# A change to a kernel

A Trainium2 kernel in raw Bass. Each change is traced through the code before it is run; then its result is given, and at the end why.

## The inputs

From the reference program:

~~~python
D_MODEL = 1024
BATCH = 1
SEQ = 256
DEPTH = 2
EPS = 1e-6
HEAD_DIM = 64
ATT_HEADS = 4
ATT_WIDTH = ATT_HEADS * HEAD_DIM
DILATED_PATTERNS = ((128, 1), (512, 4), (2048, 16))
ATT_BLOCK = 128
REL_BUCKETS = 32
REL_MAX_DISTANCE = 2048
GLA_HEADS = 4
GLA_DK = 64
GLA_DV = 128
GLA_RANK = 16
GLA_TAU = 16.0
GLA_CHUNK = 64
CONV_CH = 256
CONV_WIDTH = 3
MIX_WIDTH = ATT_WIDTH + GLA_HEADS * GLA_DV + CONV_CH
SPLIT_SIZES = (ATT_WIDTH, ATT_WIDTH, ATT_WIDTH,
               GLA_HEADS * GLA_DK, GLA_HEADS * GLA_DK,
               GLA_HEADS * GLA_DV, GLA_HEADS * GLA_DV,
               GLA_RANK,
               CONV_CH, CONV_CH, CONV_CH)
IN_COLS = 3 * ATT_WIDTH + 2 * GLA_HEADS * GLA_DK + 2 * GLA_HEADS * GLA_DV + GLA_RANK + 3 * CONV_CH
FFN_DENSE = 2816
N_EXPERTS = 8
TOP_K = 2
FFN_EXPERT = 3584
N_DENSE = (DEPTH + 1) // 2
N_MOE = DEPTH // 2
kernel_name = "hybrid_dilated_gla_shortconv_moe"
_drawn_inputs = setup_inputs
def setup_inputs(seed: int = 0) -> dict:
    key = jax.random.key(seed)
    ks = jax.random.split(key, 20)
    f32 = jnp.float32
    def nrm(k, shape, fan_in):
        return jax.random.normal(k, shape, f32) * fan_in ** -0.5
    def gain(k, shape):
        return 1.0 + 0.02 * jax.random.normal(k, shape, f32)
    return {
        "x": jax.random.normal(ks[0], (BATCH, SEQ, D_MODEL), f32),
        "w_mix_in": nrm(ks[1], (DEPTH, D_MODEL, IN_COLS), D_MODEL),
        "w_mix_out": nrm(ks[2], (DEPTH, MIX_WIDTH, D_MODEL), MIX_WIDTH),
        "g_mix": gain(ks[3], (DEPTH, D_MODEL)),
        "rel_bias": 0.2 * jax.random.normal(ks[4], (REL_BUCKETS, ATT_HEADS), f32),
        "gla_w_gate": nrm(ks[5], (DEPTH, GLA_RANK, GLA_HEADS * GLA_DK), GLA_RANK),
        "gla_b_gate": 0.1 * jax.random.normal(ks[6], (DEPTH, GLA_HEADS * GLA_DK), f32),
        "gla_g_norm": gain(ks[7], (DEPTH, GLA_DV)),
        "conv_w": nrm(ks[8], (DEPTH, CONV_WIDTH, CONV_CH), CONV_WIDTH),
        "g_ffn": gain(ks[9], (DEPTH, D_MODEL)),
        "ffn_w1": nrm(ks[10], (N_DENSE, D_MODEL, FFN_DENSE), D_MODEL),
        "ffn_w3": nrm(ks[11], (N_DENSE, D_MODEL, FFN_DENSE), D_MODEL),
        "ffn_w2": nrm(ks[12], (N_DENSE, FFN_DENSE, D_MODEL), FFN_DENSE),
        "moe_router": nrm(ks[13], (N_MOE, D_MODEL, N_EXPERTS), D_MODEL),
        "moe_w1": nrm(ks[14], (N_MOE, N_EXPERTS, D_MODEL, FFN_EXPERT), D_MODEL),
        "moe_w3": nrm(ks[15], (N_MOE, N_EXPERTS, D_MODEL, FFN_EXPERT), D_MODEL),
        "moe_w2": nrm(ks[16], (N_MOE, N_EXPERTS, FFN_EXPERT, D_MODEL), FFN_EXPERT),
        "g_final": gain(ks[17], (D_MODEL,)),
    }
def setup_inputs(seed=0):
    import zlib
    import numpy as np
    out = dict(_drawn_inputs(seed))
    spreads = {}
    factors = {}
    for name, (base, spread) in spreads.items():
        noise = np.random.default_rng([zlib.crc32(name.encode()), seed]).standard_normal(out[name].shape)
        drawn = base * np.exp(spread * noise) if base else spread * noise
        out[name] = __import__('jax').numpy.asarray(drawn.astype(out[name].dtype))
    for name, factor in factors.items():
        out[name] = (out[name] * factor).astype(out[name].dtype)
    return out
~~~

## The kernel

This version passes the check below. Parts that the changes do not touch are left out, as marked.

~~~python
from contextlib import ExitStack
import numpy as np
import concourse.bass as bass
from concourse import mybir
F32 = mybir.dt.float32
F32R = mybir.dt.float32r
I32 = mybir.dt.int32
U8 = mybir.dt.uint8
ALU = mybir.AluOpType
ACT = mybir.ActivationFunctionType
AX = mybir.AxisListType.X
ds = bass.ds
P = 128
D = 1024
SEQ = 256
NT = SEQ // P
# ... lines 17 to 24 left out
EXPERTS = 8
# ... lines 26 to 28 left out
BLOCK = 2048
LEVELS = 7
GROUPS = 3
CAP = 32 * GROUPS
SWEEPS = -(-SEQ // CAP)
QUARTER = [256, 256, 256, 128]
STEPS = len(QUARTER)
RING = 14
PER_EXPERT = 42
# ... lines 38 to 61 left out
SLOTS = 6
# ... lines 63 to 66 left out
K_COLS = K_LEV + 9 * P
# ... lines 68 to 72 left out
def raw_plan():
    slot, use, before, count, last = {}, {}, {}, [0] * SLOTS, [None] * SLOTS
# ... lines 75 to 79 left out
        use[n], last[s] = count[s], n
# ... lines 81 to 108 left out
def trunk(nc, x_in, w_mix_in, w_mix_out, g_mix, rel_bias, gla_w_gate, gla_b_gate, gla_g_norm, conv_w,
# ... lines 110 to 113 left out
    with ctx:
        at = [(nc.sbuf_base + 31) // 32 * 32]
        def place(name, cols, dt=F32, offset=None):
            size = 1 if dt == U8 else 4
            where = at[0] if offset is None else offset
            t = nc.alloc_sbuf_tensor_at(name, [P, cols], dt, offset=where)
            if offset is None:
                at[0] += (cols * size + 31) // 32 * 32
            return t
# ... lines 123 to 128 left out
        h_at = at[0]
# ... lines 130 to 133 left out
        consts = place("consts", K_COLS - 9 * P)
# ... lines 135 to 166 left out
        pT = place("pT", 1536, offset=base["qT"])
        mixed = [place(f"mixed{i}", 512, offset=base["bias0"] + 2048 * i) for i in range(3)]
        decays = [decay, place("decay_b", 512, offset=base["bias0"] + 2048 * 3)]
        log_hi = place("log_hi", 512, F32R, offset=cross_at)
        setup_sums = place("setup_sums", 9 * P, offset=base["qT"])
        go = place("go", 1024, offset=base["bias0"] + 4 * 2048)
        z_a = place("z_a", 512, offset=base["bias0"] + 4 * 2048 + 3 * 2048 + 4 * 2048)
        z_b = place("z_b", 512, offset=base["bias0"] + 4 * 2048 + 3 * 2048 + 5 * 2048)
        log_a = place("log_a", 512, offset=base["bias0"] + 4 * 2048 + 3 * 2048 + 5 * 2048)
        setup_hot = place("setup_hot", 512, offset=base["bias0"] + 4 * 2048)
        setup_rel = place("setup_rel", 8, offset=base["bias0"] + 5 * 2048)
        setup_bias = place("setup_bias", 512, offset=base["bias0"] + 4 * 2048 + 3 * 2048)
        warm = place("warm", 512, F32R, offset=base["bias0"] + 9 * 2048)
        setup_masks = place("setup_masks", LEVELS * P, I32, offset=base["bias0"] + 4 * 2048 + 3 * 2048 + 4 * 2048)
        setup_router = place("setup_router", 64, offset=base["bias0"] + 5 * 2048 + 256)
# ... lines 182 to 187 left out
        dense_end = at[0]
        at[0] = ffn_arena
        xe_all = place("xe_all", EXPERTS * KD * CAP)
        xe = place("xe", KD * CAP)
        gate_at = at[0]
        gate = [place(f"gate{i}", GROUPS * 256) for i in range(2)]
# ... lines 194 to 200 stand in the diff
        ring_at = [raw_at, raw_at + 8192, raw_at + 2 * 8192]
        ring_at += [w_at[i % 2] + 8192 * (1 + i // 2) for i in range(10)] + [w_at[0]]
        ring = [place(f"ring{i}", BLOCK, offset=ring_at[i]) for i in range(RING)]
        diag = place("diag", EXPERTS * SEQ, F32R, offset=w_at[1])
        place_rows = place("place_rows", EXPERTS * SEQ, offset=w_at[1])
        assert max(mix_end, dense_end, moe_end) <= nc.sbuf_usable_end, (mix_end, dense_end, moe_end)
        xn_hi = place("xn_hi", NT * D, F32R, offset=f_at)
        xn_lo = place("xn_lo", NT * D, F32R, offset=f_at + 4 * NT * D)
# ... lines 209 to 219 left out
        small2 = nc.alloc_sbuf_tensor_at("small2", [P, 64], F32, offset=max(mix_end, dense_end, moe_end))
        assert max(mix_end, dense_end, moe_end) + 64 * 4 + 512 + 64 <= nc.sbuf_usable_end
        gates, place1, most = small2[:, 0:16], small2[:, 16:32], small2[:, 48:49]
        most_int = nc.alloc_sbuf_tensor_at("most_int", [P, 8], I32, offset=max(mix_end, dense_end, moe_end) + 256)
        ones = nc.alloc_sbuf_tensor_at("ones", [P, P], F32, offset=max(mix_end, dense_end, moe_end) + 288)
        psum = ctx.enter_context(nc.psum_tensor("psum", [P, 8 * 512], F32))
        bank = [psum[:, 512 * i:512 * (i + 1)] for i in range(8)]
        bias_dram = nc.dram_tensor("bias_by_distance", [P, NH * 512], F32).ap()
        bias_once = nc.dram_tensor("bias_once", [NH, 512], F32).ap()
        def sem(name):
            return ctx.enter_context(nc.semaphore(name))
        raw_full = [sem(f"raw_full{i}") for i in range(SLOTS)]
        hi_ready, lo_ready, block_used = sem("hi_ready"), sem("lo_ready"), sem("block_used")
        raw_first, hi_first, lo_first = sem("raw_first"), sem("hi_first"), sem("lo_first")
        bias_spread = sem("bias_spread")
        warm_set, g_ps = sem("warm_set"), sem("g_ps")
        x_loaded = [sem(f"x_loaded{t}") for t in range(NT)]
        consts_loaded, tables_loaded, params_loaded = sem("consts_loaded"), sem("tables_loaded"), sem("params_loaded")
        hot_loaded, first_gains, gains_loaded = sem("hot_loaded"), sem("first_gains"), sem("gains_loaded")
        gate_loaded = sem("gate_loaded")
        bias_ps, bias_sb, bias_stored, bias_loaded = (sem(n) for n in ("bias_ps", "bias_sb", "bias_stored", "bias_loaded"))
        ones_set, power_set, router_split = sem("ones_set"), sem("power_set"), sem("router_split")
        masks_set, c_ps, c_sb, sums_set = sem("masks_set"), sem("c_ps"), sem("c_sb"), sem("sums_set")
        x_ready, squares, means, roots, h_ready = (sem(n) for n in ("x_ready", "squares", "means", "roots", "h_ready"))
        hT_ps, hT_hi, hT_ready = sem("hT_ps"), sem("hT_hi"), sem("hT_ready")
        q_ps, glr_ps, gq_ps, z_ps = (sem(n) for n in ("q_ps", "glr_ps", "gq_ps", "z_ps"))
        qk_sb, glr_sb, cin_sb, gqk_sb, av_sb, ln_sb = (sem(n) for n in ("qk_sb", "glr_sb", "cin_sb", "gqk_sb", "av_sb", "ln_sb"))
        log_ready, log_cast, log_split = sem("log_ready"), sem("log_cast"), sem("log_split")
        e_ps, decay_sb, level_sb, s_ps, s_sb = (sem(n) for n in ("e_ps", "decay_sb", "level_sb", "s_ps", "s_sb"))
        att_ps, logits_sb, top_sb, exp_sb, prob_ready = (sem(n) for n in ("att_ps", "logits_sb", "top_sb", "exp_sb", "prob_ready"))
        pT_ps, pT_sb, atto_ps = sem("pT_ps"), sem("pT_sb"), sem("atto_ps")
        gv_ps, gv_sb, gr_ps, gr_sb, gr_silu = (sem(n) for n in ("gv_ps", "gv_sb", "gr_ps", "gr_sb", "gr_silu"))
        conv_sb, o_ps, sq8_sb, ms8_sb, rs8_sb, go_sb, go_ps, out_ps = (
            sem(n) for n in ("conv_sb", "o_ps", "sq8_sb", "ms8_sb", "rs8_sb", "go_sb", "go_ps", "out_ps"))
        mix_hi, mix_ready = sem("mix_hi"), sem("mix_ready")
        h1_ps, h3_ps, silu_sb, g_ready, gT_ps, gT_h, gT_ready, y_ps = (
            sem(n) for n in ("h1_ps", "h3_ps", "silu_sb", "g_ready", "gT_ps", "gT_h", "gT_ready", "y_ps"))
        logit_ps, gdiff_sb, gexp_sb, chosen_sb, place_ps, place_sb, count_sb, xn_h, xn_ready = (
            sem(n) for n in ("logit_ps", "gdiff_sb", "gexp_sb", "chosen_sb", "place_ps", "place_sb", "count_sb", "xn_h", "xn_ready"))
        moe_full = [sem(f"moe_full{i}") for i in range(RING)]
        moe_used, e_silu, e_g, e_gT_ps, e_gT = (sem(n) for n in ("moe_used", "e_silu", "e_g", "e_gT_ps", "e_gT"))
# ... lines 261 to 266 stand in the diff
        stored = sem("stored")
        def ident():
            return consts[:, K_ID:K_ID + P]
        def until_now():
            return sums[:, (LEVELS + 1) * P:(LEVELS + 2) * P].bitcast(F32)
        def halves(tile_, i):
            return tile_.rearrange("p (n two h) -> p n two h", two=2, h=1 << i)
        def level_banks(n):
            o = 512 * (4, 2)[n % 2]
            return psum[:, o:o + 1024]
        def quarter(f, j, t):
            return f[:, 4 * j * SEQ:4 * (j + 1) * SEQ].rearrange("p (k s) -> p k s", k=4)[:, :, t * P:(t + 1) * P]
        def four(b):
            return b[:].rearrange("p (k s) -> p k s", k=4)
# ... lines 281 to 286 stand in the diff
        def by_group(tile_, width):
            return tile_.rearrange("p (g c) -> p g c", g=GROUPS)[:, :, 0:width]
        def gathered_into(half, k):
            o = half * 4 * KD * CAP
            return xe_all[:, o:o + 4 * KD * CAP].rearrange("p (e c) -> p e c", e=4)[:, :, k * CAP:(k + 1) * CAP]
        def gathered_from(k):
            return bank[k][:, 0:4 * CAP].rearrange("p (e c) -> p e c", e=4)
# ... lines 294 to 300 left out
        def _(sp):
            def fill(n, src, rows, cols, turn=0, per=0, uses=0):
# ... lines 303 to 305 left out
                until = None if before is None else sp.lower_val(per * turn + before + 1)
                load = sp.dma_start(dst, src)
                if until is not None:
                    load.wait_op(lo_ready, until, "sem-ge")
# ... lines 310 to 312 left out
            def mixer(l):
                b = BASE[l]
                w = ktiles(w_mix_in[l])
                for i, (c, nc_, k, nk) in enumerate(MIX_IN):
                    if l == 0 and i == 0:
                        sp.dma_start(raw[raw_slot[0]][:, 0:4 * nc_].rearrange("p (k c) -> p k c", k=4),
                                     w[:, 0:4, c:c + nc_]).then_inc(raw_first, 16)
                        sp.dma_start(raw[raw_slot[0]][:, 4 * nc_:8 * nc_].rearrange("p (k c) -> p k c", k=4),
                                     w[:, 4:8, c:c + nc_]).then_inc(raw_full[raw_slot[0]], 16)
                        continue
                    if l == 0 and i == 3:
                        sp.dma_start(setup_sums[:], consts_in[:, K_LEV:]).then_inc(tables_loaded, 16)
                        sp.dma_start(consts[:, P:], consts_in[:, P:K_LEV]).then_inc(tables_loaded, 16)
                    fill(b + i, w[:, k:k + nk, c:c + nc_], nk, nc_)
                wo = w_mix_out[l]
                for i, r in enumerate(OUT_ROWS):
                    fill(b + N_IN + i, ktiles(wo[r:r + 2 * P, :]), 2, D)
            def dense_chunk(c, turn):
                n = DENSE0 + 6 * c
                cols = ds(turn * FC + c * FC, FC)
                for i, w in enumerate((ffn_w1, ffn_w3)):
                    for k in range(2):
                        if c == 0 and i == 1 and k == 1:
                            sp.wait_ge(mix_ready, 4)
# ... lines 337 to 340 left out
            def free_slot(f, turn):
                slot = f % RING
                if f < RING and slot < RAW_FIXED:
                    sp.wait_ge(lo_ready, MOE0 - RAW_FIXED + slot + 1)
                elif f < RING:
                    sp.wait_ge(block_used, MOE0 - SLOTS + 1 + (slot - RAW_FIXED) // 2)
                return ring[slot], sp.lower_val(PER_EXPERT * turn + (f + 1))
            def load_up(f, e, turn, j, some=None):
                nk = 1 if j < STEPS - 1 else 2
                cols = 4 * QUARTER[j]
                for b in some or range(KD // nk):
                    to, until = free_slot(f + b, turn)
                    to = to[:].rearrange("p (k i c) -> p k i c", k=nk, i=2)
                    for i, w in enumerate((moe_w1, moe_w3)):
                        src = w[0].rearrange("e (k p) c -> p e k c", p=P)
                        src = src[:, ds(turn + e, 1), nk * b:nk * (b + 1), 1024 * j:1024 * j + cols]
                        sp.dma_start(to[:, :, i, :], src.rearrange("p e k c -> p (e k) c")
                                     ).wait_op(moe_used, until, "sem-ge").then_inc(moe_full[(f + b) % RING], 16)
            def load_down(f, e, turn, j):
                w = moe_w2[0].rearrange("e (k p) c -> p e k c", p=P)
                for b in range(4 if j < STEPS - 1 else 2):
                    to, until = free_slot(f + b, turn)
                    for i in range(2):
                        k = 8 * j + 2 * b + i
                        sp.dma_start(to[:, D * i:D * (i + 1)], w[:, ds(turn + e, 1), k, :].rearrange("p e c -> p (e c)")
                                     ).wait_op(moe_used, until, "sem-ge").then_inc(moe_full[(f + b) % RING], 16)
            def expert(sweep, e, turn=0, last=False):
                f = PER_SWEEP * sweep + 8 + PER_EXPERT * e
# ... lines 369 to 374 left out
                if last:
# ... lines 376 to 380 left out
            def sweep_experts(sweep):
                load_up(PER_SWEEP * sweep, 0, 0, 0)
                with sp.Fori(0, EXPERTS - 1) as e:
                    expert(sweep, 0, turn=e)
                expert(sweep, EXPERTS - 1, last=True)
            sp.dma_start(g_row[0:1, :], g_mix[0:1, :]).then_inc(first_gains, 16)
            for t in range(NT):
                sp.dma_start(x[:, t * D:(t + 1) * D], x_in[0, t * P:(t + 1) * P, :]).then_inc(x_loaded[t], 16)
            sp.dma_start(consts[:, 0:P], consts_in[:, 0:P]).then_inc(consts_loaded, 16)
# ... lines 390 to 392 left out
            with sp.Fori(0, DENSE_FULL - 3) as c:
# ... lines 394 to 397 left out
                fill(n + i, ktiles(w[0])[:, :, DENSE_FULL * FC:], KD, HALF)
            fill(n + 2, ktiles(ffn_w2[0][DENSE_FULL * FC:, :]), 2, D)
            mixer(1)
            sweep_experts(0)
            sp.wait_ge(count_sb, 1)
            count = sp.value_load(most_int[0:1, 0:1], min_val=0, max_val=SEQ)
# ... lines 404 to 409 stand in the diff
            sp.wait_ge(stored, 16 * NT)
        @block.gpsimd
        def _(pool):
            def gains(row):
                pool.dma_start(g_row[:], bass.AP(tensor=row.tensor, offset=row.offset, ap=[[0, P], [1, D]])
                               ).then_inc(gains_loaded, 16)
# ... lines 416 to 419 left out
            def bias_tiles(l):
                for i, (tile_, n) in enumerate(((bias0, P), (bias1, 2 * P))):
                    src = bass.AP(tensor=bias_dram.tensor, offset=255 - P * i, ap=[[NH * 512 - 1, P], [512, NH], [1, n]])
                    pool.dma_start(tile_[:].rearrange("p (h s) -> p h s", h=NH), src).then_inc(bias_loaded, 16)
            def root(i):
                for t in range(NT):
                    pool.wait_ge(means, 2 * i + t + 1)
                    nc.gpsimd.tensor_tensor(rs[:, t:t + 1], ms[:, t:t + 1], power[:, 0:1], ALU.pow).then_inc(roots, 1)
# ... lines 428 to 431 left out
            root(0)
# ... lines 433 to 442 left out
            pool.dma_start(bias_dram, bass.AP(tensor=bias_once.tensor, offset=bias_once.offset, ap=[[0, P], [1, NH * 512]])
# ... lines 444 to 450 left out
            pool.wait_ge(h_ready, 2)
            gains(g_ffn[0])
            head_roots(0)
            root(1)
            pool.wait_ge(h_ready, 4)
            gains(g_mix[1])
            root(2)
            pool.wait_ge(x_ready, 4)
            pool.wait_ge(ones_set, 4)
            gate_weights(1)
            bias_tiles(1)
            pool.wait_ge(h_ready, 6)
            gains(g_ffn[1])
            head_roots(1)
            root(3)
# ... lines 466 to 471 stand in the diff
                s, w = raw_slot[n], n % SLOTS
                size = block_size(n)
                act.wait_ge(raw_full[s], 16 * (per // SLOTS) * turn + 16 * raw_use[n])
                if n >= SLOTS:
                    late = 2 if n in (BASE[1] + 1, BASE[1] + 2) else 0
                    act.wait_ge(block_used, per * turn + n - SLOTS + 1 + late)
                nc.scalar.copy(whi[w][:, 0:size], raw[s][:, 0:size]).then_inc(hi_ready, 1)
            def norm_squares(i, t):
                act.wait_ge(x_ready, 2 * (i - 1) + t + 1) if i else act.wait_ge(x_loaded[t], 16)
                nc.scalar.activation(h[:, t * D:(t + 1) * D], x[:, t * D:(t + 1) * D], ACT.Square,
                                     accum_out=sq[:, t:t + 1]).then_inc(squares, 1)
            def turn_hi(i, t):
                for j in range(2):
                    act.wait_ge(hT_ps, 4 * i + 2 * t + j + 1)
                    nc.scalar.copy(quarter(f_hi, j, t), four(bank[2 * t + j])).then_inc(hT_hi, 1)
# ... lines 487 to 491 left out
            def mixer(l):
                b = BASE[l]
                act.wait_ge(gr_ps, l + 1)
                nc.scalar.copy(gr[:, 0:512], bank[4][:]).then_inc(gr_sb, 1)
                act.wait_ge(block_used, b + 1)
                nc.scalar.copy(av[:], bank[5][:]).then_inc(av_sb, 1)
                split(b + 6)
                act.wait_ge(block_used, b + 3)
                nc.scalar.copy(gr[:, 512:1024], bank[6][:]).then_inc(gr_sb, 1)
# ... lines 501 to 504 left out
                nc.scalar.copy(glr[0:RANK, :], bank[2][0:RANK, 0:256]).then_inc(glr_sb, 1)
                act.wait_ge(block_used, b + 5)
                nc.scalar.copy(cin[:], bank[3][:]).then_inc(cin_sb, 1)
# ... lines 508 to 511 left out
                nc.scalar.copy(qT[:], bank[0][:]).then_inc(qk_sb, 1)
                act.wait_ge(block_used, b + 7)
                nc.scalar.copy(kT[:], bank[1][:]).then_inc(qk_sb, 1)
# ... lines 515 to 521 left out
                nc.scalar.copy(log_hi[:], log_a[:]).then_inc(log_cast, 1)
                act.wait_ge(gv_ps, l + 1)
                nc.scalar.copy(gv[:, 0:512], bank[5][:]).then_inc(gv_sb, 1)
# ... lines 525 to 533 left out
                nc.scalar.copy(gv[:, 512:1024], bank[6][:]).then_inc(gv_sb, 1)
# ... lines 535 to 548 left out
                nc.scalar.copy(gkT[:], bank[5][:]).then_inc(gqk_sb, 1)
                for j in range(3):
                    act.wait_ge(pT_ps, 3 * l + j + 1)
                    nc.scalar.copy(pT[:, 512 * j:512 * (j + 1)], bank[j][:]).then_inc(pT_sb, 1)
# ... lines 553 to 562 left out
                nc.scalar.copy(f_hi[:, 0:512], bank[0][:]).then_inc(mix_hi, 1)
                act.wait_ge(conv_sb, l + 1)
                nc.scalar.copy(f_hi[:, 512:1024], cy[:]).then_inc(mix_hi, 1)
# ... lines 566 to 586 left out
                norm_squares(2 * l + 1, 1)
# ... lines 588 to 593 left out
            def d_gT(c, t, turn=0, width=FC):
                act.wait_ge(gT_ps, 2 * turn + 2 * c + t + 1)
                nc.scalar.copy(gT_hi[t][:, 0:width], bank[2 * t][:, 0:width]).then_inc(gT_h, 1)
            def dense_chunk(c, turn=0):
# ... lines 598 to 609 left out
                else:
# ... lines 611 to 614 left out
                    norm_squares(2, 0)
# ... lines 616 to 619 left out
                    norm_squares(2, 1)
# ... lines 621 to 624 left out
            def silu(sweep, j, p, e, turn):
                act.wait_ge(moe_used, blocks_done(sweep, p + PER_EXPERT * e, turn))
                q = QUARTER[j]
                nc.scalar.activation(by_group(gate[j % 2][:], q), banks(j)[:, :, 0:q], ACT.Silu).then_inc(e_silu, 1)
            def turned(sweep, j, e, turn):
                act.wait_ge(e_gT_ps, STEPS * turn + (STEPS * (EXPERTS * sweep + e) + j + 1))
                q = QUARTER[j]
                nc.scalar.copy(by_group(gT[:], q), banks(j)[:, :, 0:q]).then_inc(e_gT, 1)
            def expert(sweep, e, turn=0, last=False):
# ... lines 634 to 640 stand in the diff
                    for k in range(0, KD, 2):
                        act.wait_ge(xe_ps, 2 * KD * sweep + KD * half + k + 1)
                        nc.scalar.copy(gathered_into(half, k), gathered_from(k)).then_inc(xe_act, 1)
                with act.Fori(0, EXPERTS - 1) as e:
                    expert(sweep, 0, turn=e)
                expert(sweep, EXPERTS - 1, last=True)
            for t in range(NT):
                norm_squares(0, t)
            act.wait_ge(raw_first, 16)
            nc.scalar.copy(whi[0][:, 0:1024], raw[raw_slot[0]][:, 0:1024]).then_inc(hi_first, 1)
            turn_hi(0, 0)
            act.wait_ge(raw_full[raw_slot[0]], 16)
            nc.scalar.copy(whi[0][:, 1024:2048], raw[raw_slot[0]][:, 1024:2048]).then_inc(hi_ready, 1)
            turn_hi(0, 1)
            act.wait_ge(bias_ps, 1)
            nc.scalar.copy(setup_bias[0:NH, :], bank[4][0:NH, :]).then_inc(bias_sb, 1)
# ... lines 657 to 659 left out
            nc.scalar.copy(router_hi[:], setup_router[:]).then_inc(router_split, 1)
# ... lines 661 to 667 left out
            dense_chunk(DENSE_FULL - 1)
            dense_chunk(DENSE_FULL)
            mixer(1)
            act.wait_ge(logit_ps, 1)
            for t in range(NT):
                nc.scalar.copy(xn_hi[:, t * D:(t + 1) * D], h[:, t * D:(t + 1) * D]).then_inc(xn_h, 1)
# ... lines 674 to 686 stand in the diff
            def link(ins):
                step[0] += 1
                ins.then_inc(dve_step, 1)
                dve.wait_ge(dve_step, step[0])
            def split(n, turn=0, per=0):
                s, w = raw_slot[n], n % SLOTS
# ... lines 693 to 696 left out
            def rest(dst, src, hi, sem_in, value, sem_out):
                dve.wait_ge(sem_in, value)
                nc.vector.tensor_tensor(dst, src, hi.bitcast(F32), ALU.subtract).then_inc(sem_out, 1)
            def norm_row(i, t):
                dve.wait_ge(squares, 2 * i + t + 1)
                nc.vector.tensor_scalar(ms[:, t:t + 1], sq[:, t:t + 1], 1.0 / D, EPS, ALU.mult, ALU.add).then_inc(means, 1)
                dve.wait_ge(roots, 2 * i + t + 1)
                if i == 0:
                    dve.wait_ge(g_ps, 1)
# ... lines 706 to 712 stand in the diff
                for j in range(2):
                    rest(quarter(f_lo, j, t), four(bank[2 * t + j]), quarter(f_hi, j, t),
                         hT_hi, 4 * i + 2 * t + j + 1, hT_ready)
            def norm(i, t):
                norm_row(i, t)
# ... lines 718 to 720 left out
            def mixer(l):
# ... lines 722 to 730 left out
                rest(log_lo[:], log_a[:], log_hi[:], log_cast, l + 1, log_split)
# ... lines 732 to 850 left out
                for t in range(NT):
# ... lines 852 to 856 left out
                    ins.then_inc(x_ready, 1)
# ... lines 858 to 870 left out
            def dense_chunk(c, turn=0):
# ... lines 872 to 883 left out
                else:
# ... lines 885 to 888 left out
                    for t in range(NT):
# ... lines 890 to 894 left out
                        ins.then_inc(x_ready, 1)
# ... lines 896 to 905 left out
            def picks(half):
                for t in range(NT):
                    o = 4 * CAP * t
                    iota = consts[:, K_IOTA:K_IOTA + CAP].rearrange("p (e c) -> p e c", e=1).broadcast_to([P, 4, CAP])
                    at_ = place1[:, EXPERTS * t + 4 * half:EXPERTS * t + 4 * half + 4]
                    at_ = at_.rearrange("p (e c) -> p e c", c=1).broadcast_to([P, 4, CAP])
# ... lines 912 to 917 left out
            def first_rows(sweep):
                dve.wait_ge(xe_act, KD * sweep + 4)
                dve.wait_ge(xe_dve, KD * sweep + 4)
                nc.vector.tensor_copy(xe[:], xe_all[:, 0:KD * CAP]).then_inc(xe_sb, 1)
            def route():
# ... lines 923 to 952 left out
                nc.vector.tensor_copy(most_int[:, 0:1], most).then_inc(count_sb, 1)
# ... lines 954 to 957 left out
                for e in range(0, EXPERTS, 2):
                    one = ident().rearrange("p (e t c) -> p e t c", e=1, t=1).broadcast_to([P, 2, NT, P])
                    at_ = place1.rearrange("p (t e c) -> p e t c", t=NT, c=1)[:, e:e + 2].broadcast_to([P, 2, NT, P])
                    nc.vector.tensor_tensor(diag[:, SEQ * e:SEQ * (e + 2)].rearrange("p (e t c) -> p e t c", e=2, t=NT),
                                            one, at_, ALU.mult).then_inc(diag_sb, 1)
# ... lines 963 to 971 left out
                for t in range(NT):
                    o = EXPERTS * t
                    link(nc.vector.tensor_scalar(hot2[:, o:o + EXPERTS], hot2[:, o:o + EXPERTS], g2[:, t:t + 1], None,
                                                 ALU.mult))
                for t in range(NT):
                    o = EXPERTS * t
                    link(nc.vector.scalar_tensor_tensor(gates[:, o:o + EXPERTS], hot1[:, o:o + EXPERTS], g1[:, t:t + 1],
                                                        hot2[:, o:o + EXPERTS], ALU.mult, ALU.add))
                nc.vector.memset(small2[:, 54:55], 0.0).then_inc(added, 1)
            def mult(sweep, j, e, turn):
                dve.wait_ge(e_silu, STEPS * turn + (STEPS * (EXPERTS * sweep + e) + j + 1))
                q = QUARTER[j]
                hidden_ = by_group(gate[j % 2][:], q)
                nc.vector.tensor_tensor(hidden_, hidden_, banks(j)[:, :, q:2 * q], ALU.mult).then_inc(e_g, 1)
            def picks_turned(e, turn):
                if isinstance(turn, int):
                    dve.wait_ge(rows_sb, 4)
                for g in range(GROUPS):
                    ins = nc.vector.tensor_scalar(pickT[:, SEQ * g:SEQ * (g + 1)],
                                                  place_rows[:, ds(SEQ * turn + SEQ * e, SEQ)],
                                                  consts[:, K_SLOT + g:K_SLOT + g + 1], None, ALU.is_equal)
                ins.then_inc(pickT_sb, 1)
            def expert(sweep, e, turn=0, last=False):
                v = turn + (EXPERTS * sweep + e)
                mult(sweep, 0, e, turn)
                picks_turned(e, turn)
                for j in range(1, STEPS):
                    mult(sweep, j, e, turn)
                if not last:
# ... lines 1001 to 1013 stand in the diff
                if sweep:
                    link(nc.vector.tensor_scalar(place1, place1, -float(CAP), None, ALU.add))
                    slots = consts[:, K_SLOT:K_SLOT + GROUPS]
                    link(nc.vector.tensor_scalar(slots, slots, float(CAP), None, ALU.add))
                    for half in range(2):
# ... lines 1019 to 1022 left out
                with dve.Fori(0, EXPERTS - 1) as e:
                    expert(sweep, 0, turn=e)
                expert(sweep, EXPERTS - 1, last=True)
# ... lines 1026 to 1032 left out
            nc.vector.memset(small2[:, 56:57], 0.0).then_inc(moe_used, RING)
            for t in range(NT):
                norm_row(0, t)
            first = raw[raw_slot[0]]
            dve.wait_ge(hi_first, 1)
            nc.vector.tensor_tensor(wlo[0][:, 0:1024], first[:, 0:1024], whi[0][:, 0:1024].bitcast(F32),
                                    ALU.subtract).then_inc(lo_first, 1)
            dve.wait_ge(hi_ready, 1)
            nc.vector.tensor_tensor(wlo[0][:, 1024:2048], first[:, 1024:2048], whi[0][:, 1024:2048].bitcast(F32),
# ... lines 1042 to 1058 left out
            with dve.Fori(0, DENSE_FULL - 3) as c:
                dense_chunk(2, c)
            dense_chunk(DENSE_FULL - 1)
            dense_chunk(DENSE_FULL)
            dve.wait_ge(x_ready, 4)
            ones_row(1)
# ... lines 1065 to 1079 stand in the diff
            def split3(dst, a_hi, a_lo, b_hi, b_lo, start, stop):
                mm(dst, a_hi, b_hi, start=start, stop=False)
                mm(dst, a_hi, b_lo, start=False, stop=False)
                return mm(dst, a_lo, b_hi, start=False, stop=stop)
            def weights(n, k, cols, c0, c1):
                w = n % SLOTS
                return (whi[w][:, k * cols + c0:k * cols + c1], wlo[w][:, k * cols + c0:k * cols + c1])
            def rows(k, t):
                o = k * SEQ + t * P
                return f_hi[:, o:o + P], f_lo[:, o:o + P]
            def feats(k):
                return f_hi[:, k * SEQ:(k + 1) * SEQ], f_lo[:, k * SEQ:(k + 1) * SEQ]
            def turn_rows(i, t):
                pe.wait_ge(h_ready, 2 * i + t + 1)
                for k in range(KD):
                    ins = pe.transpose(bank[2 * t + k // 4][:, k % 4 * P:(k % 4 + 1) * P],
                                       h[:, t * D + k * P:t * D + (k + 1) * P], ident())
                    if k % 4 == 3:
                        ins.then_inc(hT_ps, 1)
            def by_feature(blocks, cols, outs, free=True):
                ks = [(n, k) for n, nk in blocks for k in range(nk)]
                for i, (bk, at_, c, signal) in enumerate(outs):
                    for j, (n, k) in enumerate(ks):
# ... lines 1103 to 1106 left out
                        ins = split3(bank[bk][:, at_:at_ + SEQ], w_hi, w_lo, f_h, f_l, j == 0, j == len(ks) - 1)
                        if free and i == len(outs) - 1 and k == dict(blocks)[n] - 1:
                            ins.then_inc(block_used, 1)
                    if signal is not None:
                        ins.then_inc(signal, 1)
            def by_token_parts(n, nk, cols, t, bk, at_, i):
                o = bank[bk][:, at_:at_ + cols]
                pe.wait_ge(lo_ready, n + 1)
                for k in range(nk):
# ... lines 1116 to 1118 left out
                    mm(o, rows(k, t)[0], w_hi, start=k == 0, stop=False)
                    mm(o, rows(k, t)[0], w_lo, start=False, stop=False)
                pe.wait_ge(hT_ready, 4 * i + 2 * t + 2)
                for k in range(nk):
                    ins = mm(o, rows(k, t)[1], weights(n, k, cols, 0, cols)[0], start=False, stop=k == nk - 1)
# ... lines 1124 to 1153 left out
            def first_values():
                def part(t, ks, f, w, first=False, last=False):
                    for k in ks:
                        ins = mm(bank[5][:, 256 * t:256 * (t + 1)], f[:, k * SEQ + t * P:k * SEQ + (t + 1) * P],
                                 w[:, 256 * k:256 * (k + 1)], start=first and k == 0, stop=last and k == KD - 1,
                                 skip_group_check=True)
# ... lines 1160 to 1182 left out
            def mixer(l):
# ... lines 1184 to 1269 left out
                def conv_part(out_, half):
                    n = b + 11 + half
                    pe.wait_ge(lo_ready, n + 1)
                    bk, at_ = 1, SEQ * (out_ % 2)
# ... lines 1274 to 1444 left out
            def gather(sweep):
                for half in range(2):
                    pe.wait_ge(pick_sb, 4 * sweep + 2 * half + 2)
                    for k in range(KD):
                        if half:
                            pe.wait_ge((xe_act, xe_dve)[k % 2], KD * sweep + k // 2 + 1)
                        elif k == 5:
                            pe.wait_ge(count_sb, 1)
                        o = bank[k][:, 0:4 * CAP]
                        for t in range(NT):
                            a = t * D + k * P
                            chosen_ = pick[half][:, 4 * CAP * t:4 * CAP * (t + 1)]
                            mm(o, xn_hi[:, a:a + P], chosen_, start=t == 0, stop=False)
                            ins = mm(o, xn_lo[:, a:a + P], chosen_, start=False, stop=t == NT - 1)
                        ins.then_inc(xe_ps, 1)
            def turn_places():
                pe.wait_ge(diag_sb, 1 + 4)
                for i in range(4):
                    mm(bank[3 + i], ones_r[:], diag[:, 512 * i:512 * (i + 1)], start=True, stop=True)\
                        .then_inc(rows_ps, 1)
            def arrived(f, turn):
                pe.wait_ge(moe_full[f % RING], 96 * turn + 32 * (f // RING + 1))
            def e_up(j, f, turn, rows_, some):
                q = QUARTER[j]
                nk = 1 if j < STEPS - 1 else 2
                for b in some:
                    w = ring[(f + b) % RING][:].rearrange("p (k i c) -> p k i c", k=nk, i=2)
                    arrived(f + b, turn)
                    for kk in range(nk):
                        k = nk * b + kk
                        for g in range(GROUPS):
                            for t in range(4):
                                o = 32 * t
                                ins = mm(banks(j)[o:o + 32, g, 0:2 * q].rearrange("p (i c) -> p i c", i=2),
                                         rows_[:, k * CAP + 32 * g:k * CAP + 32 * (g + 1)],
                                         w[:, kk, :, q * t:q * (t + 1)], start=k == 0, stop=k == KD - 1)
                    ins.then_inc(moe_used, 1)
            def e_turn(sweep, j, e, turn):
                pe.wait_ge(e_g, STEPS * turn + (STEPS * (EXPERTS * sweep + e) + j + 1))
                for g in range(GROUPS):
                    for b in range(QUARTER[j] // P):
                        ins = pe.transpose(banks(j)[:, g, b * P:(b + 1) * P],
                                           gate[j % 2][:, 256 * g + b * P:256 * g + (b + 1) * P], ident())
                ins.then_inc(e_gT_ps, 1)
            def e_down(sweep, j, f, e, turn):
                pe.wait_ge(e_gT, STEPS * turn + (STEPS * (EXPERTS * sweep + e) + j + 1))
                nb = QUARTER[j] // P
                for n in range(4 * nb):
                    t, b = n // nb, n % nb
                    w = ring[(f + n // 2) % RING]
                    if n % 2 == 0:
                        arrived(f + n // 2, turn)
                    for g in range(GROUPS):
                        a = 256 * g + b * P + 32 * t
                        for q in range(4):
                            o = 1024 * (n % 2) + 256 * q
                            ins = mm(bank[6 + g // 2][32 * q:32 * (q + 1), 256 * (g % 2):256 * (g % 2 + 1)],
                                     gT[:, a:a + 32], w[:, o:o + 256], start=j == 0 and n == 0 and g != 1,
# ... lines 1503 to 1520 stand in the diff
                pe.wait_ge(added, v + 1)
                e_up(1, f, turn, xe, range(0, 4))
                e_turn(sweep, 0, e, turn)
                e_up(1, f, turn, xe, range(4, 8))
                e_down(sweep, 0, f + 8, e, turn)
                e_up(2, f + 12, turn, xe, range(0, 4))
                e_turn(sweep, 1, e, turn)
                e_up(2, f + 12, turn, xe, range(4, 8))
                e_down(sweep, 1, f + 20, e, turn)
                e_up(3, f + 24, turn, xe, range(0, 2))
                e_turn(sweep, 2, e, turn)
                e_up(3, f + 24, turn, xe, range(2, 4))
# ... lines 1533 to 1546 stand in the diff
                f = PER_SWEEP * sweep
                pe.wait_ge(xe_act, KD * sweep + 4 + 2)
                pe.wait_ge(xe_dve, KD * sweep + 4 + 1)
                e_up(0, f, 0, xe_all, range(0, 4))
                pe.wait_ge(xe_act, KD * (sweep + 1))
                pe.wait_ge(xe_dve, KD * (sweep + 1))
# ... lines 1553 to 1556 left out
                pe.wait_ge(xe_sb, EXPERTS * sweep + 1)
                if sweep == 0:
                    for e in range(EXPERTS - 1):
                        expert(sweep, e)
                else:
                    with pe.Fori(0, EXPERTS - 1) as e:
                        expert(sweep, 0, turn=e)
                expert(sweep, EXPERTS - 1, last=True)
# ... lines 1565 to 1578 left out
            for t in range(NT):
# ... lines 1580 to 1583 left out
                for k in range(KD):
                    if k % 4 == 0:
                        pe.wait_ge(hT_hi, 12 + 2 * t + k // 4 + 1)
                    mm(o, rows(k, t)[0], router_hi[:, 8 * k:8 * k + 8], start=k == 0, stop=False)
                    mm(o, rows(k, t)[0], router_lo[:, 8 * k:8 * k + 8], start=False, stop=False)
                pe.wait_ge(hT_ready, 12 + 2 * t + 2)
                for k in range(KD):
                    ins = mm(o, rows(k, t)[1], router_hi[:, 8 * k:8 * k + 8], start=False, stop=k == KD - 1)
# ... lines 1592 to 1599 left out
            mm(bank[5][:, 16:24], ones[:], chosen[:, 8:16], start=False, stop=True).then_inc(place_ps, 1)
# ... lines 1601 to 1603 left out
            pe.wait_ge(count_sb, 1)
            count = pe.value_load(most_int[0:1, 0:1], min_val=0, max_val=SEQ)
# ... lines 1606 to 1631 left out
~~~

## The check

Each version is built for the chip and then run in the instruction-level simulator with its race detector on. The run must end, and the outputs must be finite and agree with the reference within bounds. A version can fail by a data race, a semaphore race, a deadlock, NaN or inf, wrong values, a read of memory that it has not written, or a refusal by the build. The simulator fills memory that was never written with NaN and refuses most reads of bytes that still belong to an earlier tile.

## Change 1, to the kernel above

~~~diff
--- before.py
+++ after.py
@@ -194,7 +194,7 @@
         pick = [place(f"pick{i}", NT * 4 * CAP, F32R, offset=gate_at + i * 4 * NT * 4 * CAP) for i in range(2)]
         gT = place("gT", GROUPS * 256)
         y_hi = place("y_hi", GROUPS * 256, F32R)
-        y_lo = place("y_lo", GROUPS * 256, F32R, offset=h_at)
+        y_lo = place("y_lo", GROUPS * 256, F32R, offset=h_at + 4 * D)
         pickT = place("pickT", GROUPS * SEQ, F32R)
         ones_r = place("ones_r", P, F32R)
         moe_end = at[0]
@@ -261,6 +261,7 @@
         pick_sb, xe_ps, xe_act, xe_dve, xe_sb, pickT_sb = (
             sem(n) for n in ("pick_sb", "xe_ps", "xe_act", "xe_dve", "xe_sb", "pickT_sb"))
         diag_sb, rows_ps, rows_sb = sem("diag_sb"), sem("rows_ps"), sem("rows_sb")
+        down_end = sem("down_end")
         y_sb, y_split, back_ps, added = (sem(n) for n in ("y_sb", "y_split", "back_ps", "added"))
         rel_set = sem("rel_set")
         act_step, dve_step = sem("act_step"), sem("dve_step")
@@ -281,6 +282,8 @@
         block = ctx.enter_context(nc.Block())
         def blocks_done(sweep, p, turn=0):
             return PER_EXPERT * turn + (RING + PER_SWEEP * sweep + 2 * 4 + p + 1)
+        def y_count(sweep, e, turn=0):
+            return turn + ((EXPERTS - 1 + GROUPS) * sweep + e)
         def banks(j):
             o = 3 * 512 * (j % 2)
             return psum[:, o:o + 3 * 512].rearrange("p (g c) -> p g c", g=GROUPS)
@@ -404,6 +407,7 @@
             with sp.If(count > CAP):
                 for sweep in range(1, SWEEPS):
                     sweep_experts(sweep)
+                sp.wait_ge(h_ready, 12)
             for t in range(NT):
                 sp.wait_ge(h_ready, 8 + t + 1)
                 sp.dma_start(out[0, t * P:(t + 1) * P, :], h[:, t * D:(t + 1) * D]).then_inc(stored, 16)
@@ -466,6 +470,10 @@
             pool.wait_ge(h_ready, 8)
             gains(g_final)
             root(4)
+            pool.wait_ge(count_sb, 1)
+            count = pool.value_load(most_int[0:1, 0:1], min_val=0, max_val=SEQ)
+            with pool.If(count > CAP):
+                root(5)
         @block.scalar
         def _(act):
             def split(n, turn=0, per=0):
@@ -634,7 +642,13 @@
                 for j, p in enumerate((-1, 7, 19, 27)):
                     silu(sweep, j, p, e, turn)
                     turned(sweep, j, e, turn)
-                act.wait_ge(moe_used, blocks_done(sweep, PER_EXPERT * e + (33 if last else 37), turn))
+                if last:
+                    for g in range(GROUPS):
+                        act.wait_ge(down_end, GROUPS * sweep + g + 1)
+                        o = 256 * g
+                        nc.scalar.copy(y_hi[:, o:o + 256], psum[:, 6 * 512 + o:6 * 512 + o + 256]).then_inc(y_sb, 1)
+                    return
+                act.wait_ge(moe_used, blocks_done(sweep, PER_EXPERT * e + 37, turn))
                 nc.scalar.copy(y_hi[:], psum[:, 6 * 512:6 * 512 + GROUPS * 256]).then_inc(y_sb, 1)
             def sweep_experts(sweep):
                 for half in range(2):
@@ -674,13 +688,15 @@
             act.wait_ge(gdiff_sb, 1)
             nc.scalar.activation(gexp, gdiff, ACT.Exp).then_inc(gexp_sb, 1)
             sweep_experts(0)
+            for t in range(NT):
+                norm_squares(4, t)
             act.wait_ge(count_sb, 1)
             count = act.value_load(most_int[0:1, 0:1], min_val=0, max_val=SEQ)
             with act.If(count > CAP):
                 for sweep in range(1, SWEEPS):
                     sweep_experts(sweep)
-            for t in range(NT):
-                norm_squares(4, t)
+                for t in range(NT):
+                    norm_squares(5, t)
         @block.vector
         def _(dve):
             step = [0]
@@ -706,7 +722,7 @@
                     nc.vector.scalar_tensor_tensor(h[:, t * D:(t + 1) * D], psum[:, 6 * 512:8 * 512], rs[:, t:t + 1],
                                                    x[:, t * D:(t + 1) * D], ALU.mult, ALU.mult).then_inc(h_ready, 1)
                     return
-                dve.wait_ge(gains_loaded, 16 * i)
+                dve.wait_ge(gains_loaded, 16 * min(i, 4))
                 nc.vector.scalar_tensor_tensor(h[:, t * D:(t + 1) * D], x[:, t * D:(t + 1) * D], rs[:, t:t + 1],
                                                g_row[:], ALU.mult, ALU.mult).then_inc(h_ready, 1)
             def turn_lo(i, t):
@@ -1001,13 +1017,24 @@
                     dve.wait_ge(moe_used, blocks_done(sweep, PER_EXPERT * e + 27, turn))
                     n = KD * CAP
                     nc.vector.tensor_copy(xe[:], xe_all[:, ds(n * turn + n * (e + 1), n)]).then_inc(xe_sb, 1)
-                rest(y_lo[:], psum[:, 6 * 512:6 * 512 + GROUPS * 256], y_hi[:], y_sb, v + 1, y_split)
-                dve.wait_ge(back_ps, v + 1)
-                for t in range(NT):
+                if last:
+                    for g in range(GROUPS):
+                        o = 256 * g
+                        rest(y_lo[:, o:o + 256], psum[:, 6 * 512 + o:6 * 512 + o + 256], y_hi[:, o:o + 256],
+                             y_sb, y_count(sweep, e) + g + 1, y_split)
+                else:
+                    rest(y_lo[:], psum[:, 6 * 512:6 * 512 + GROUPS * 256], y_hi[:],
+                         y_sb, y_count(sweep, e, turn) + 1, y_split)
+                for t in range(NT):
+                    dve.wait_ge(back_ps, 2 * turn + (2 * (EXPERTS * sweep + e) + t + 1))
                     back = psum[:, 3 * 512:7 * 512].rearrange("p (q c) -> p q c", q=4)[:, :, 256 * t:256 * (t + 1)]
                     old = x[:, t * D:(t + 1) * D].rearrange("p (q c) -> p q c", q=4)
                     ins = nc.vector.scalar_tensor_tensor(old, back, gates[:, ds(turn + (e + EXPERTS * t), 1)], old,
                                                          ALU.mult, ALU.add)
+                    if last and sweep in (0, SWEEPS - 1):
+                        ins.then_inc(x_ready, 1)
+                if last and sweep in (0, SWEEPS - 1):
+                    return
                 ins.then_inc(added, 1)
                 dve.wait_ge(added, v + 2)
             def sweep_experts(sweep):
@@ -1065,15 +1092,18 @@
             mixer(1)
             route()
             sweep_experts(0)
+            for t in range(NT):
+                norm_row(4, t)
             dve.wait_ge(count_sb, 1)
             count = dve.value_load(most_int[0:1, 0:1], min_val=0, max_val=SEQ)
             with dve.If(count > CAP):
+                dve.wait_ge(x_ready, 8)
+                dve.wait_ge(h_ready, 10)
+                nc.vector.memset(small2[:, 55:56], 0.0).then_inc(added, 1)
                 for sweep in range(1, SWEEPS):
                     sweep_experts(sweep)
-            for t in range(NT):
-                nc.vector.tensor_copy(small2[:, 52 + t:53 + t], x[:, t * D:t * D + 1]).then_inc(x_ready, 1)
-            for t in range(NT):
-                norm_row(4, t)
+                for t in range(NT):
+                    norm_row(5, t)
         @block.tensor
         def _(pe):
             mm = nc.tensor.matmul
@@ -1503,18 +1533,51 @@
                                      stop=j == STEPS - 1 and n == 4 * nb - 1, skip_group_check=True)
                     if n % 2:
                         ins.then_inc(moe_used, 1)
-            def scatter(v):
-                pe.wait_ge(y_split, v + 1)
+            def last_down(sweep, f, e):
+                j = STEPS - 1
+                pe.wait_ge(e_gT, STEPS * EXPERTS * sweep + STEPS * e + j + 1)
+                tiles = 4 * QUARTER[j] // P
+                for b in range(tiles // 2):
+                    arrived(f + b, 0)
+                for g in range(GROUPS):
+                    for n in range(tiles):
+                        w = ring[(f + n // 2) % RING]
+                        t, b = n // (QUARTER[j] // P), n % (QUARTER[j] // P)
+                        a = 256 * g + b * P + 32 * t
+                        stationary = gT[:, a:a + 32]
+                        for q in range(4):
+                            o = 1024 * (n % 2) + 256 * q
+                            ins = mm(bank[6 + g // 2][32 * q:32 * (q + 1), 256 * (g % 2):256 * (g % 2 + 1)],
+                                     stationary, w[:, o:o + 256], start=False, stop=n == tiles - 1,
+                                     skip_group_check=True)
+                        if g == GROUPS - 1 and n % 2:
+                            ins.then_inc(moe_used, 1)
+                    if g < GROUPS - 1:
+                        ins.then_inc(down_end, 1)
+                mm(bank[0][:, 0:8], ident(), consts[:, 0:8], start=True, stop=True).then_inc(down_end, 1)
+            def back(t, g, start):
+                for part in (y_hi, y_lo):
+                    for q in range(4):
+                        a = SEQ * g + t * P
+                        ins = mm(bank[3 + q][:, 256 * t:256 * (t + 1)], pickT[32 * q:32 * (q + 1), a:a + P],
+                                 part[32 * q:32 * (q + 1), 256 * g:256 * (g + 1)], start=start and part is y_hi,
+                                 stop=g == GROUPS - 1 and part is y_lo, skip_group_check=True)
+                return ins
+            def scatter(sweep, e, turn, v):
+                pe.wait_ge(y_split, y_count(sweep, e, turn) + 1)
                 pe.wait_ge(pickT_sb, v + 1)
                 for t in range(NT):
                     for g in range(GROUPS):
-                        for part in (y_hi, y_lo):
-                            for q in range(4):
-                                a = SEQ * g + t * P
-                                ins = mm(bank[3 + q][:, 256 * t:256 * (t + 1)], pickT[32 * q:32 * (q + 1), a:a + P],
-                                         part[32 * q:32 * (q + 1), 256 * g:256 * (g + 1)],
-                                         start=g == 0 and part is y_hi, stop=g == GROUPS - 1 and part is y_lo)
-                ins.then_inc(back_ps, 1)
+                        ins = back(t, g, g == 0)
+                    ins.then_inc(back_ps, 1)
+            def scatter_by_group(sweep):
+                pe.wait_ge(pickT_sb, EXPERTS * (sweep + 1))
+                for g in range(GROUPS):
+                    pe.wait_ge(y_split, y_count(sweep, EXPERTS - 1) + g + 1)
+                    for t in range(NT):
+                        ins = back(t, g, g == 0 and t == 0)
+                        if g == GROUPS - 1:
+                            ins.then_inc(back_ps, 1)
             def expert(sweep, e, turn=0, last=False):
                 v = turn + (EXPERTS * sweep + e)
                 f = PER_SWEEP * sweep + 8 + PER_EXPERT * e
@@ -1533,14 +1596,14 @@
                 e_down(sweep, 2, f + 28, e, turn)
                 e_turn(sweep, 3, e, turn)
                 if last:
-                    e_down(sweep, 3, f + 32, e, turn)
-                    scatter(v)
+                    last_down(sweep, f + 32, e)
+                    scatter_by_group(sweep)
                 else:
                     pe.wait_ge(xe_sb, v + 2)
                     e_up(0, f + 32, turn, xe, range(0, 4))
                     e_down(sweep, 3, f + 36, e, turn)
                     e_up(0, f + 34, turn, xe, range(4, 6))
-                    scatter(v)
+                    scatter(sweep, e, turn, v)
                     e_up(0, f + 34, turn, xe, range(6, 8))
             def sweep_experts(sweep):
                 gather(sweep)
~~~

### Trace

1. The diff, in order.
- `y_lo` moves from `h_at` to `h_at + 4 * D`.
- New semaphore `down_end` and helper `y_count`.
- SP waits `h_ready` 12 inside the If.
- Pool reads the count and may run `root(5)`.
- ACT: the last expert copies `y_hi` in three group pieces from banks 6 and 7. Norm 4 squares move before the If, and norm 5 squares go inside it.
- DVE: the gains wait is capped. `rest` is split by group for the last expert. `back_ps` is waited per `t`. The last adds of sweeps 0 and 2 signal `x_ready` instead of `added`. Norms 4 and 5 are arranged like ACT's.
- PE: new `last_down`, `back`, `scatter` and `scatter_by_group`.

2. Does `y_lo` collide with h? It takes 768 floats, 3072 bytes, from byte 4096 of h, which is the t=1 row half. `norm_squares(4, 0)` writes bytes 0 to 4095 after `x_ready` 7, which may come while PE still reads `y_lo` for t=1. These bytes are disjoint. `norm_squares(4, 1)` waits for `x_ready` 8, given by the add that waited for `back_ps` 16, the last scatter matmul. The second half is therefore free.

3. Counts of `y_count`. For sweep 0 and e=0..6 the values are 0..6, so the waits are 1..7. For e=7 the base is 7 and the groups wait for 8, 9, 10. Sweep 1 starts at 9·1+0 = 9, but ten increments have come. `EXPERTS - 1 + GROUPS` is 8 - 1 + 3 = 10, so the base is really 10 and the first wait is 11. The nine was an arithmetic slip, and the formula is consistent.

4. `added`. Routing gives 1. Experts 0 to 6 take it to 8. Expert 7 gives none. Inside the If the memset makes it 9, which is what PE awaits for v=8. `x_ready` goes 6, 7, 8, and sweep 2 (`SWEEPS` = ceil(256/96) = 3) makes 9 and 10. Norm 5 waits for 9 and 10. The gains wait is min(5,4)·16 = 64, and four loads follow the first row. `h_ready` 12 is reached by norm 5 on the same branch. No deadlock appears in these counts.

5. `last_down`. Tiles = 4·128/128 = 4, with blocks f+32 and f+33 (`arrived(f + b, 0)`). Per group, n runs 0..3. `start=False` is right, since j=0 opened banks 6 and 7. `moe_used` is raised at n=1 and n=3 of g=2, two increments, as before. `down_end` gets 1, 2, then 3 from a dummy matmul into `bank[0][:, 0:8]`. Is bank 0 idle? Its last users are j=2, and PE has waited for `e_gT` of j=2 and j=3, after ACT's and DVE's reads. The dummy completes after the group 2 matmuls, because matmuls complete in program order. It harms nothing.

6. Where do `y` and the scatter output lie? `last_down` writes `bank[6 + g // 2]` at column 256·(g % 2): group 0 in bank 6 columns 0-255, group 1 in bank 6 columns 256-511, group 2 in bank 7 columns 0-255. `back` writes `bank[3 + q][:, 256 * t:256 * (t + 1)]` for q 0..3, so q=3 writes bank 6, all 128 partitions.

7. The scatter of expert 7, sweep 0, by hand.
- g=0: PE waits for `y_split` 8, which is DVE's `rest` of group 0 only.
- t=0, q=3 writes bank 6 columns 0-255. Group 0 has been read by ACT (`y_sb` 8 precedes `y_split` 8) and by DVE.
- t=1, q=3 writes bank 6 columns 256-511, which hold group 1's y.

Who still reads those columns? ACT's copy for g=1, after `down_end` 2, and DVE's `rest` for g=1, after `y_sb` 9, which signals `y_split` 9. PE asks for `y_split` 9 only on entering g=1, after the g=0, t=1 write. Is there another edge? `pickT_sb` 8 comes from `picks_turned`, earlier on DVE. `down_end` flows from PE outward. Nothing makes PE wait for either group 1 read. In practice the reads may finish during group 2's matmuls, but no wait says so. The removed form waited for one `y_split` over all three groups and so covered bank 6. This is an unordered write against two reads of the same bytes.

8. Is t=0 of the output read while PE works on the same banks? In `scatter` PE signals `back_ps` after t=0, then goes straight on to t=1 in banks 3-6 at columns 256-511. DVE waits for `back_ps` 2v+1 and reads `psum[:, 3 * 512:7 * 512]`, columns 0-255 of banks 3-6. No wait lies between t=0 and t=1 on PE. The bytes differ, yet the bank and quadrants are the same. The Trainium skill's page on PSUM says two engines on one bank and 32-partition quadrant collide even at disjoint columns, and that guarding must be by bank. The old code signalled only after both t. This arises from expert 0 onwards, and in `scatter_by_group` too at g=2.

9. Accumulation bits. In `scatter_by_group`, start is true only for g=0, t=0, `y_hi`. Each q clears its own bank, so t=1 finds clear bits and overwrites. In `scatter`, t=1's `start=True` clears bits after t=0 is complete, and the data stay. The sums would be right if ordered.

10. Remaining places. Pool's count read follows `count_sb` 1. `rs` and `ms` reuse in norm 5 follows `h_ready` 10. SP's stores wait for 12 on the overflow branch, so they do not overlap norm 5's h writes. x is added at t=0 while ACT reads only t=0 after `x_ready` 7, which is ordered. The omitted lines do not bear on steps 7 and 8.

11. Weighing. Both findings are missing orders on PSUM, not hangs or bad counts. The bank sharing of step 8 comes first, at expert 0. If only bytes were compared, step 7 would still stand in every run at expert 7: PE's write of bank 6 columns 256-511 against ACT's and DVE's group 1 reads. Values may well come out right in the simulated timing, which leaves the race detector as the expected point of failure. The forecast is a data race.

Verdict before the run: it fails with a data race (chance of passing: 6 in 100).

### Result

The version failed with a data race.

~~~text
PsumBankConflict: PSUM bank conflict (core 0): DVE READ(psum) and the earlier PE WRITE(psum) both use PSUM bank 3, partitions 0-31, and nothing orders them: the earlier instruction is PE instruction #3461 and engine DVE is only synchronized with PE instructions through #3440.
Prior Instruction I-7358 :  PE Matmult out=[dt.float32@psum_set+1792:[[4096, 128], [1, 256]]] in=[dt.float32r@y_lo_130_set+512:[[768, 32], [1, 256]], dt.float32r@pickT_131_set+640:[[768, 32], [1, 128]]] start_tensor_calc=False stop_tensor_calc=True tile_size=(32, 128) tile_position=(0, 0) 
Current Instruction I-3343 : DVE TensorScalarPtr out=[dt.float32@x_64_set:[[2048, 128], [1, 1024]]] in=[dt.float32@psum_set+1536:[[4096, 128], [512, 4], [1, 256]], dt.float32@small2_151_set:R[DVE_tmp_3344][[64, 128], [1, 1]], dt.float32@x_64_set:[[2048, 128], [1, 1024]]] op0=AluOpType.mult reverse0=False op1=AluOpType.add reverse1=False apply_transpose=False is_tensor_scalar_addr=False is_scalar_tensor_tensor=True is_tensor_tensor_scan=False negate_second_output=False 
~~~

## Trying a fix

Step 8: PE's `psum_set+1792` is bank 3, t=1, g=2; DVE's `psum_set+1536` is t=0, and `back_ps` orders PE only through #3440. Step 7 also stands. The same slip recurs in bank 6: `last_down` writes group 1 during ACT's group 0 read, and ACT and DVE overlap there.

~~~diff
--- before.py
+++ after.py
@@ -284,5 +284,5 @@
             return PER_EXPERT * turn + (RING + PER_SWEEP * sweep + 2 * 4 + p + 1)
         def y_count(sweep, e, turn=0):
-            return turn + ((EXPERTS - 1 + GROUPS) * sweep + e)
+            return turn + ((EXPERTS - 1 + 2) * sweep + e)
         def banks(j):
             o = 3 * 512 * (j % 2)
@@ -644,8 +644,8 @@
                     turned(sweep, j, e, turn)
                 if last:
-                    for g in range(GROUPS):
-                        act.wait_ge(down_end, GROUPS * sweep + g + 1)
-                        o = 256 * g
-                        nc.scalar.copy(y_hi[:, o:o + 256], psum[:, 6 * 512 + o:6 * 512 + o + 256]).then_inc(y_sb, 1)
+                    for i in range(2):
+                        act.wait_ge(down_end, 2 * sweep + i + 1)
+                        o, end = 512 * i, min(512 * (i + 1), 256 * GROUPS)
+                        nc.scalar.copy(y_hi[:, o:end], psum[:, 6 * 512 + o:6 * 512 + end]).then_inc(y_sb, 1)
                     return
                 act.wait_ge(moe_used, blocks_done(sweep, PER_EXPERT * e + 37, turn))
@@ -1019,13 +1019,13 @@
                     nc.vector.tensor_copy(xe[:], xe_all[:, ds(n * turn + n * (e + 1), n)]).then_inc(xe_sb, 1)
                 if last:
-                    for g in range(GROUPS):
-                        o = 256 * g
-                        rest(y_lo[:, o:o + 256], psum[:, 6 * 512 + o:6 * 512 + o + 256], y_hi[:, o:o + 256],
-                             y_sb, y_count(sweep, e) + g + 1, y_split)
+                    for i in range(2):
+                        o, end = 512 * i, min(512 * (i + 1), 256 * GROUPS)
+                        rest(y_lo[:, o:end], psum[:, 6 * 512 + o:6 * 512 + end], y_hi[:, o:end],
+                             y_sb, y_count(sweep, e) + i + 1, y_split)
                 else:
                     rest(y_lo[:], psum[:, 6 * 512:6 * 512 + GROUPS * 256], y_hi[:],
                          y_sb, y_count(sweep, e, turn) + 1, y_split)
-                for t in range(NT):
-                    dve.wait_ge(back_ps, 2 * turn + (2 * (EXPERTS * sweep + e) + t + 1))
+                dve.wait_ge(back_ps, 2 * turn + (2 * (EXPERTS * sweep + e) + NT))
+                for t in range(NT):
                     back = psum[:, 3 * 512:7 * 512].rearrange("p (q c) -> p q c", q=4)[:, :, 256 * t:256 * (t + 1)]
                     old = x[:, t * D:(t + 1) * D].rearrange("p (q c) -> p q c", q=4)
@@ -1553,5 +1553,5 @@
                         if g == GROUPS - 1 and n % 2:
                             ins.then_inc(moe_used, 1)
-                    if g < GROUPS - 1:
+                    if g == 1:
                         ins.then_inc(down_end, 1)
                 mm(bank[0][:, 0:8], ident(), consts[:, 0:8], start=True, stop=True).then_inc(down_end, 1)
@@ -1574,5 +1574,5 @@
                 pe.wait_ge(pickT_sb, EXPERTS * (sweep + 1))
                 for g in range(GROUPS):
-                    pe.wait_ge(y_split, y_count(sweep, EXPERTS - 1) + g + 1)
+                    pe.wait_ge(y_split, y_count(sweep, EXPERTS - 1) + g // 2 + 1)
                     for t in range(NT):
                         ins = back(t, g, g == 0 and t == 0)
~~~

DVE reads banks 3-6 only after both halves. The last expert hands over bank 6, then bank 7, so ACT, DVE and PE never share one unordered, and the scatter enters bank 6 after both reads. The risk is the counts: `y_sb` and `y_split` now take nine steps a sweep, `down_end` two, with waits 8 and 9 for expert 7. Early norm 4 was never reached by the failing run and may hide another fault. A pass is likely. Chance of passing: 82 in 100.

The patched version passed the check.

The pass fits bank ordering as the cure. It proves no hunk alone, least of all those for bank 6, which the failing run did not reach, and it was not on a chip. The single `back_ps` wait gives up the overlap of the t=0 add with PE's t=1 scatter; pairing groups 0 and 1 gives up their separate hand-over. Group 2's hand-over and the early norm 4 stay.

## Why change 1 failed

The rule is in the message and on the Trainium skill's PSUM page: order engines by bank and 32-partition quadrant, not by bytes. The kernel before the change signalled `back_ps` once, after both `t`, and issued one `y_split` over all three groups. On the chip the result would be at risk too if the accesses overlap, since the page reports the error and wrong reads even at disjoint columns.

The trace in hindsight. Step 8 decided it, with the right lines, banks and reason. Step 3's nine is corrected there to 10.

Step 7's unordered write of group 1's columns in bank 6 was not reached by the failing run. Step 7 weighs the t=0 write by its columns alone, though that write shares bank 6 with the same group 1 reads and nothing orders it against them. In the patched version PE enters the scatter only after the `y_split` that covers groups 0 and 1.

The trace missed further bank sharings, also not reached. `down_end` after g=0 let ACT copy bank 6 columns 0-255, and DVE's `rest` of group 0 read them, while PE wrote g=1 into columns 256-511; the patched version signals first at `g == 1`. ACT's copy of group 1 and DVE's `rest` of group 0 could also read bank 6 together, since nothing orders them, and the PSUM page counts reads against reads. The patched version has ACT copy bank 6 in one piece before DVE's `rest` of it, and ACT's next copy is from bank 7.

To carry over. When one completion signal over several PSUM pieces is split into a signal per piece, check that whatever another engine does beside the reader of one piece, reads included, lies in another bank or quadrant or is ordered by a wait. Disjoint columns of one bank and quadrant are not enough.
